# Re-timing the sparse-token expert rows: the u-row dot products run on into the value phase, and the gelu, weighting and row fetches move to match

A Trainium2 kernel in raw Bass, reviewed for correctness before it was run.

## The reference

~~~python
import math
import jax, jax.numpy as jnp
from jax import lax
import numpy as np
D_MODEL = 1024
BATCH = 1
SEQ = 512
DEPTH = 1
CHUNK = 64
D_MIX = D_MODEL
S5_WIDTH = 512
S5_GROUP = 16
S5_GROUPS = S5_WIDTH // S5_GROUP
S5_STATE = 64
S5_DT_MIN = 1e-3
S5_DT_MAX = 1e-1
MLA_WIDTH = D_MIX - S5_WIDTH
MLA_HEADS = 8
MLA_NOPE = 64
MLA_ROPE = 32
MLA_V = MLA_WIDTH // MLA_HEADS
Q_LORA = 384
KV_LORA = 256
ROPE_THETA = 10000.0
Q_BLOCK = 128
D_IN = S5_WIDTH + Q_LORA + KV_LORA + MLA_ROPE
PEER_HEADS = 8
PEER_NKEYS = 128
PEER_EXPERTS = PEER_NKEYS * PEER_NKEYS
PEER_QDIM = 256
PEER_HALF = PEER_QDIM // 2
PEER_TOPK = 16
PEER_BLOCK = 128
DEEPNORM_ALPHA = (2.0 * DEPTH) ** 0.25
DEEPNORM_BETA = (8.0 * DEPTH) ** -0.25
NORM_EPS = 1e-6
MASK_VALUE = -1e30
kernel_name = "hybrid_s5_mla_peer_block"
def _layernorm(x, g, b):
    xf = x.astype(jnp.float32)
    mu = jnp.mean(xf, axis=-1, keepdims=True)
    var = jnp.mean(jnp.square(xf - mu), axis=-1, keepdims=True)
    y = (xf - mu) * lax.rsqrt(var + NORM_EPS) * g.astype(jnp.float32) + b.astype(jnp.float32)
    return y.astype(x.dtype)
def _rmsnorm(x, g):
    xf = x.astype(jnp.float32)
    y = xf * lax.rsqrt(jnp.mean(xf * xf, axis=-1, keepdims=True) + NORM_EPS) * g.astype(jnp.float32)
    return y.astype(x.dtype)
def _rope_angles(positions):
    inv_freq = ROPE_THETA ** (-jnp.arange(0, MLA_ROPE, 2, dtype=jnp.float32) / MLA_ROPE)
    ang = positions.astype(jnp.float32)[..., None] * inv_freq
    return jnp.cos(ang), jnp.sin(ang)
def _apply_rope(x, cos, sin):
    x1, x2 = jnp.split(x, 2, axis=-1)
    cos = cos.astype(x.dtype)
    sin = sin.astype(x.dtype)
    return jnp.concatenate([x1 * cos - x2 * sin, x2 * cos + x1 * sin], axis=-1)
def _complex_affine_combine(left, right):
    a1r, a1i, b1r, b1i = left
    a2r, a2i, b2r, b2i = right
    ar = a2r * a1r - a2i * a1i
    ai = a2r * a1i + a2i * a1r
    br = a2r * b1r - a2i * b1i + b2r
    bi = a2r * b1i + a2i * b1r + b2i
    return (ar, ai, br, bi)
def _s5_mixer(u, lam_re, lam_im, log_dt, b_re, b_im, c_re, c_im, d, w_glu, b_glu):
    bsz, L, _ = u.shape
    ug = u.reshape(bsz, L, S5_GROUPS, S5_GROUP)
    dt = jnp.exp(log_dt)[:, None]
    mag = jnp.exp(lam_re * dt)
    ab_re = mag * jnp.cos(lam_im * dt)
    ab_im = mag * jnp.sin(lam_im * dt)
    den = lam_re * lam_re + lam_im * lam_im
    nr = ab_re - 1.0
    coef_re = (nr * lam_re + ab_im * lam_im) / den
    coef_im = (ab_im * lam_re - nr * lam_im) / den
    bb_re = coef_re[..., None] * b_re - coef_im[..., None] * b_im
    bb_im = coef_re[..., None] * b_im + coef_im[..., None] * b_re
    bu_re = jnp.einsum('blgh,gph->blgp', ug, bb_re)
    bu_im = jnp.einsum('blgh,gph->blgp', ug, bb_im)
    a_re = jnp.broadcast_to(ab_re, (1, L) + ab_re.shape)
    a_im = jnp.broadcast_to(ab_im, (1, L) + ab_im.shape)
    _, _, s_re, s_im = lax.associative_scan(_complex_affine_combine, (a_re, a_im, bu_re, bu_im), axis=1)
    y = jnp.einsum('blgp,ghp->blgh', s_re, c_re) - jnp.einsum('blgp,ghp->blgh', s_im, c_im)
    y = y.reshape(bsz, L, S5_WIDTH) + d * u
    y = jax.nn.gelu(y)
    return y * jax.nn.sigmoid(y @ w_glu + b_glu)
def _mla_mixer(cq, ckv, kr, cos, sin, q_norm, w_uq, kv_norm, w_ukv):
    bsz, L, _ = cq.shape
    q = (_rmsnorm(cq, q_norm) @ w_uq).reshape(bsz, L, MLA_HEADS, MLA_NOPE + MLA_ROPE)
    q_nope = q[..., :MLA_NOPE]
    q_pe = _apply_rope(q[..., MLA_NOPE:], cos[:, :, None, :], sin[:, :, None, :])
    kv = (_rmsnorm(ckv, kv_norm) @ w_ukv).reshape(bsz, L, MLA_HEADS, MLA_NOPE + MLA_V)
    k_nope = kv[..., :MLA_NOPE]
    v = kv[..., MLA_NOPE:]
    k_pe = _apply_rope(kr, cos, sin)
    scale = (MLA_NOPE + MLA_ROPE) ** -0.5
    n_blk = L // Q_BLOCK
    k_chunk = jnp.arange(L) // CHUNK
    def q_block(args):
        qn, qp, blk = args
        s = jnp.einsum('bqhd,bkhd->bhqk', qn, k_nope) + jnp.einsum('bqhr,bkr->bhqk', qp, k_pe)
        s = s.astype(jnp.float32) * scale
        q_chunk = (blk * Q_BLOCK + jnp.arange(Q_BLOCK)) // CHUNK
        mask = k_chunk[None, :] <= q_chunk[:, None]
        s = jnp.where(mask[None, None], s, MASK_VALUE)
        p = jax.nn.softmax(s, axis=-1).astype(v.dtype)
        return jnp.einsum('bhqk,bkhd->bqhd', p, v)
    qn_b = q_nope.reshape(bsz, n_blk, Q_BLOCK, MLA_HEADS, MLA_NOPE).transpose(1, 0, 2, 3, 4)
    qp_b = q_pe.reshape(bsz, n_blk, Q_BLOCK, MLA_HEADS, MLA_ROPE).transpose(1, 0, 2, 3, 4)
    out = lax.map(q_block, (qn_b, qp_b, jnp.arange(n_blk)))
    return out.transpose(1, 0, 2, 3, 4).reshape(bsz, L, MLA_WIDTH)
def _peer(h, w_query, keys1, keys2, u_tab, v_tab):
    bsz, L, dm = h.shape
    hb = h.reshape((bsz * L) // PEER_BLOCK, PEER_BLOCK, dm)
    def token_block(ht):
        q = (ht @ w_query).reshape(PEER_BLOCK, PEER_HEADS, PEER_QDIM)
        s1 = jnp.einsum('thd,hkd->thk', q[..., :PEER_HALF], keys1)
        s2 = jnp.einsum('thd,hkd->thk', q[..., PEER_HALF:], keys2)
        v1, i1 = lax.top_k(s1, PEER_TOPK)
        v2, i2 = lax.top_k(s2, PEER_TOPK)
        cand = (v1[..., :, None] + v2[..., None, :]).reshape(PEER_BLOCK, PEER_HEADS, PEER_TOPK * PEER_TOPK)
        top_s, top_c = lax.top_k(cand, PEER_TOPK)
        e1 = jnp.take_along_axis(i1, top_c // PEER_TOPK, axis=-1)
        e2 = jnp.take_along_axis(i2, top_c % PEER_TOPK, axis=-1)
        expert = e1 * PEER_NKEYS + e2
        g = jax.nn.softmax(top_s.astype(jnp.float32), axis=-1).astype(ht.dtype)
        act = jax.nn.gelu(jnp.einsum('thkd,td->thk', u_tab[expert], ht))
        return jnp.einsum('thk,thkd->td', g * act, v_tab[expert])
    return lax.map(token_block, hb).reshape(bsz, L, dm)
def setup_inputs(seed: int = 0) -> dict:
    key = jax.random.key(seed)
    ks = jax.random.split(key, 40)
    nrm = jax.random.normal
    f32 = jnp.float32
    x = nrm(ks[0], (BATCH, SEQ, D_MODEL), f32)
    c = nrm(ks[1], (BATCH, D_MODEL), f32)
    offset = jax.random.randint(ks[2], (BATCH, 1), 0, 4096, dtype=jnp.int32)
    positions = (offset + jnp.arange(SEQ, dtype=jnp.int32)[None, :]).astype(jnp.int32)
    w_ada = nrm(ks[3], (DEPTH, D_MODEL, 6 * D_MODEL), f32) * (0.5 * D_MODEL ** -0.5)
    b_ada = 0.02 * nrm(ks[4], (DEPTH, 6 * D_MODEL), f32)
    w_in = nrm(ks[5], (DEPTH, D_MODEL, D_IN), f32) * D_MODEL ** -0.5
    s5_lambda_re = -0.5 + 0.01 * nrm(ks[6], (DEPTH, S5_GROUPS, S5_STATE), f32)
    s5_lambda_im = jnp.broadcast_to(math.pi * jnp.arange(S5_STATE, dtype=f32), (DEPTH, S5_GROUPS, S5_STATE)) + 0.0
    s5_log_dt = jax.random.uniform(ks[7], (DEPTH, S5_GROUPS), f32, math.log(S5_DT_MIN), math.log(S5_DT_MAX))
    s5_b_re = nrm(ks[8], (DEPTH, S5_GROUPS, S5_STATE, S5_GROUP), f32) * (2.0 * S5_GROUP) ** -0.5
    s5_b_im = nrm(ks[9], (DEPTH, S5_GROUPS, S5_STATE, S5_GROUP), f32) * (2.0 * S5_GROUP) ** -0.5
    s5_c_re = nrm(ks[10], (DEPTH, S5_GROUPS, S5_GROUP, S5_STATE), f32) * (2.0 * S5_STATE) ** -0.5
    s5_c_im = nrm(ks[11], (DEPTH, S5_GROUPS, S5_GROUP, S5_STATE), f32) * (2.0 * S5_STATE) ** -0.5
    s5_d = nrm(ks[12], (DEPTH, S5_WIDTH), f32)
    s5_w_glu = nrm(ks[13], (DEPTH, S5_WIDTH, S5_WIDTH), f32) * S5_WIDTH ** -0.5
    s5_b_glu = 0.02 * nrm(ks[14], (DEPTH, S5_WIDTH), f32)
    mla_q_norm = 1.0 + 0.02 * nrm(ks[15], (DEPTH, Q_LORA), f32)
    mla_w_uq = nrm(ks[16], (DEPTH, Q_LORA, MLA_HEADS * (MLA_NOPE + MLA_ROPE)), f32) * Q_LORA ** -0.5
    mla_kv_norm = 1.0 + 0.02 * nrm(ks[17], (DEPTH, KV_LORA), f32)
    mla_w_ukv = nrm(ks[18], (DEPTH, KV_LORA, MLA_HEADS * (MLA_NOPE + MLA_V)), f32) * KV_LORA ** -0.5
    gn_s5 = 1.0 + 0.02 * nrm(ks[19], (DEPTH, S5_WIDTH), f32)
    gn_mla = 1.0 + 0.02 * nrm(ks[20], (DEPTH, MLA_WIDTH), f32)
    w_out = nrm(ks[21], (DEPTH, D_MIX, D_MODEL), f32) * (D_MIX ** -0.5 * DEEPNORM_BETA)
    ln1_g = 1.0 + 0.02 * nrm(ks[22], (DEPTH, D_MODEL), f32)
    ln1_b = 0.02 * nrm(ks[23], (DEPTH, D_MODEL), f32)
    peer_w_query = nrm(ks[24], (DEPTH, D_MODEL, PEER_HEADS * PEER_QDIM), f32) * D_MODEL ** -0.5
    peer_keys1 = nrm(ks[25], (DEPTH, PEER_HEADS, PEER_NKEYS, PEER_HALF), f32) * PEER_HALF ** -0.5
    peer_keys2 = nrm(ks[26], (DEPTH, PEER_HEADS, PEER_NKEYS, PEER_HALF), f32) * PEER_HALF ** -0.5
    peer_u = nrm(ks[27], (DEPTH, PEER_EXPERTS, D_MODEL), f32) * D_MODEL ** -0.5
    peer_v = nrm(ks[28], (DEPTH, PEER_EXPERTS, D_MODEL), f32) * DEEPNORM_BETA
    ln2_g = 1.0 + 0.02 * nrm(ks[29], (DEPTH, D_MODEL), f32)
    ln2_b = 0.02 * nrm(ks[30], (DEPTH, D_MODEL), f32)
    return {"x": x, "c": c, "positions": positions, "w_ada": w_ada, "b_ada": b_ada, "w_in": w_in,
            "s5_lambda_re": s5_lambda_re, "s5_lambda_im": s5_lambda_im, "s5_log_dt": s5_log_dt,
            "s5_b_re": s5_b_re, "s5_b_im": s5_b_im, "s5_c_re": s5_c_re, "s5_c_im": s5_c_im,
            "s5_d": s5_d, "s5_w_glu": s5_w_glu, "s5_b_glu": s5_b_glu,
            "mla_q_norm": mla_q_norm, "mla_w_uq": mla_w_uq, "mla_kv_norm": mla_kv_norm, "mla_w_ukv": mla_w_ukv,
            "gn_s5": gn_s5, "gn_mla": gn_mla, "w_out": w_out, "ln1_g": ln1_g, "ln1_b": ln1_b,
            "peer_w_query": peer_w_query, "peer_keys1": peer_keys1, "peer_keys2": peer_keys2,
            "peer_u": peer_u, "peer_v": peer_v, "ln2_g": ln2_g, "ln2_b": ln2_b}
def reference(x, c, positions, w_ada, b_ada, w_in,
              s5_lambda_re, s5_lambda_im, s5_log_dt, s5_b_re, s5_b_im, s5_c_re, s5_c_im,
              s5_d, s5_w_glu, s5_b_glu,
              mla_q_norm, mla_w_uq, mla_kv_norm, mla_w_ukv,
              gn_s5, gn_mla, w_out, ln1_g, ln1_b,
              peer_w_query, peer_keys1, peer_keys2, peer_u, peer_v, ln2_g, ln2_b):
    cos, sin = _rope_angles(positions)
    c_act = jax.nn.silu(c)
    splits = [S5_WIDTH, S5_WIDTH + Q_LORA, S5_WIDTH + Q_LORA + KV_LORA]
    for l in range(DEPTH):
        mod = c_act @ w_ada[l] + b_ada[l]
        sh1, sc1, g1, sh2, sc2, g2 = jnp.split(mod[:, None, :], 6, axis=-1)
        h = x * (1.0 + sc1) + sh1
        proj = h @ w_in[l]
        u, cq, ckv, kr = jnp.split(proj, splits, axis=-1)
        y_s5 = _s5_mixer(u, s5_lambda_re[l], s5_lambda_im[l], s5_log_dt[l], s5_b_re[l], s5_b_im[l],
                         s5_c_re[l], s5_c_im[l], s5_d[l], s5_w_glu[l], s5_b_glu[l])
        y_mla = _mla_mixer(cq, ckv, kr, cos, sin, mla_q_norm[l], mla_w_uq[l], mla_kv_norm[l], mla_w_ukv[l])
        y_mix = jnp.concatenate([_rmsnorm(y_s5, gn_s5[l]), _rmsnorm(y_mla, gn_mla[l])], axis=-1) @ w_out[l]
        x = _layernorm(DEEPNORM_ALPHA * x + (1.0 + g1) * y_mix, ln1_g[l], ln1_b[l])
        h = x * (1.0 + sc2) + sh2
        y_ff = _peer(h, peer_w_query[l], peer_keys1[l], peer_keys2[l], peer_u[l], peer_v[l])
        x = _layernorm(DEEPNORM_ALPHA * x + (1.0 + g2) * y_ff, ln2_g[l], ln2_b[l])
    return x
_drawn_inputs = setup_inputs
def setup_inputs(seed=0):
    import zlib
    import numpy as np
    out = dict(_drawn_inputs(seed))
    spreads = {}
    factors = {'s5_lambda_re': 8.0, 's5_b_glu': 3.728, 'mla_q_norm': 3.45, 'ln2_g': 2.955, 'ln2_b': 2.768}
    for name, (base, spread) in spreads.items():
        noise = np.random.default_rng([zlib.crc32(name.encode()), seed]).standard_normal(out[name].shape)
        drawn = base * np.exp(spread * noise) if base else spread * noise
        out[name] = __import__('jax').numpy.asarray(drawn.astype(out[name].dtype))
    for name, factor in factors.items():
        out[name] = (out[name] * factor).astype(out[name].dtype)
    return out
~~~

## The kernel before

This version passed the check below.

Parts that the change does not touch are left out, as marked.

~~~python
import numpy as np
import concourse.bass as bass
from concourse import mybir
F32 = mybir.dt.float32
F32R = mybir.dt.float32r
U32 = mybir.dt.uint32
F16 = mybir.dt.float16
BF16 = mybir.dt.bfloat16
I32 = mybir.dt.int32
ACT = mybir.ActivationFunctionType
ALU = mybir.AluOpType
AXX = mybir.AxisListType.X
P = 128
KB = 1024
T = 512
TT = T // P
D = 1024
DK = D // P
S5W, GROUPS, GH, NS = 512, 32, 16, 64
SK = S5W // P
NQ = GROUPS // 2
CH = 8
NC = T // CH
QL, KVL, ROPE, NOPE, HEADS, VD = 384, 256, 32, 64, 8, 64
QK, KK = QL // P, KVL // P
D_IN = S5W + QL + KVL + ROPE
NMOD = 6 * D // P
PH, PKEYS, PTOP, PHALF = 8, 128, 16, 128
ALPHA = 2.0 ** 0.25
EPS = 1e-6
SCALE = float(NOPE + ROPE) ** -0.5
MASKED = -1e30
TWO_PI = 2.0 * np.pi
# ... lines 34 to 36 left out
ROUND = 1.5 * 2**23
SIN_MAX = 3.1415925
ROWS = [("c", 8), ("b_ada", 48), ("s5_d", 4), ("s5_b_glu", 4), ("gn_s5", 4), ("gn_mla", 4),
# ... lines 40 to 44 left out
NROWS = _n
TURNS = 6
class Plan:
    def __init__(self, nc):
        self.nc = nc
        self.u_scr = nc.dram_tensor("u_scr", (S5W, T), F32).ap()
        self.mod_scr = nc.dram_tensor("mod_scr", (2, 4, 512), F32).ap()
        self.y_scr = nc.dram_tensor("y_scr", (S5W, T), F32).ap()
        self.x1_scr = nc.dram_tensor("x1_scr", (T, D), F32).ap()
        self.g_scr = nc.dram_tensor("g_scr", (P, TD // CHK, PKEYS, CHK), F32).ap()
        self.act_scr = nc.dram_tensor("act_scr", (PKEYS, P, TD), F32).ap()
# ... lines 56 to 60 left out
    def sem(self, name):
        return self.nc.alloc_semaphore(name)
# ... lines 63 to 124 left out
def condition(nc, io, k, ps):
# ... lines 126 to 137 left out
    PART = [0, 2, 1, 3] + list(range(4, 12))
# ... lines 139 to 175 left out
    FIRST = [(k.uT[:, m], slice(m * P, (m + 1) * P), 1 + m) for m in range(SK)]
    FIRST += [(k.cqT[:, m], slice(S5W + m * P, S5W + (m + 1) * P), 5 + m) for m in range(2)]
    LATER = [(k.kr32[:, :], slice(D_IN - ROPE, D_IN), 7), (k.ckvT[:, 0], slice(S5W + QL, S5W + QL + P), 1),
# ... lines 179 to 273 left out
    def _(dve):
# ... lines 275 to 277 left out
        b_ada = k.cols[:, ROW_AT["b_ada"]:ROW_AT["b_ada"] + NMOD]
        def reduce_angle(x, r_sin, r_cos, whole, done):
            step(v.tensor_scalar(whole, x, 1.0 / TWO_PI, ROUND, ALU.mult, ALU.add))
            step(v.tensor_scalar(whole, whole, -ROUND, None, ALU.add))
# ... lines 282 to 284 left out
            step(v.scalar_tensor_tensor(r_cos, r_sin, np.pi / 2, whole, ALU.add, ALU.add))
            v.tensor_scalar(r_cos, r_cos, SIN_MAX, -SIN_MAX, ALU.min, ALU.max)
            step.tell(v.tensor_scalar(r_sin, r_sin, SIN_MAX, -SIN_MAX, ALU.min, ALU.max), done)
        def modulation(i):
            dve.wait_ge(k.mod_cols, i + 1)
# ... lines 290 to 472 left out
NOPE_AT = (slice(0, NOPE), slice(NOPE, P))
ROPE_AT = [slice(at, at + ROPE) for at in (64, 0, 96, 32)]
MASK_AT = [slice(at, at + ROPE) for at in (96, 32, 64, 0)]
def project(nc, io, k, ps):
# ... lines 477 to 533 left out
    def _(act):
# ... lines 535 to 549 left out
        for i in range(4):
            evac([(k.qh[i // 2][rows, 2 * (i % 2) + odd], ps[rows, n % 4]) for odd, rows in enumerate(NOPE_AT)], n)
            n += 1
        act.wait_ge(k.mod_tail, 1)
        for i in range(4):
            evac([(k.kh[rows, 2 * i + odd], ps[rows, n % 4]) for odd, rows in enumerate(NOPE_AT)], n)
            n += 1
        for i in range(TT):
# ... lines 558 to 560 left out
    def _(dve):
# ... lines 562 to 602 left out
        def rope_q(i):
# ... lines 604 to 607 left out
            for r in range(4):
                rows = ROPE_AT[r]
                ins = tt(k.qh[i][rows, r], q[rows], k.ropet[rows, :], ALU.add)
            step.tell(ins, k.d2_evac, 8 + 2 * i + 2, by=2)
        dve.wait_ge(k.d2_out, 1)
# ... lines 613 to 642 left out
        for r in range(4):
            rows = ROPE_AT[r]
            tt(k.kh[rows, r::4, :], k.krT[rows, 0].unsqueeze(1).broadcast_to([ROPE, 2, T]),
               k.ropet[rows, :].unsqueeze(1).broadcast_to([ROPE, 2, T]), ALU.add)
    @k.block.tensor
    def _(pe):
# ... lines 649 to 673 left out
        for j in range(8):
            part, b = j // 4, j % 4
            if j >= 4:
                pe.wait_ge(k.d2_evac, j - 3)
            elif j == 2:
                pe.wait_ge(k.modrow_ready, 1)
            for q in range(4 * b, 4 * b + 4):
# ... lines 681 to 724 left out
def attend(nc, io, k, ps):
# ... lines 726 to 729 left out
    TURN_AT = {2 + 2 * j: j for j in range(5)}
    SB = (0, 1, 2, 7)
# ... lines 732 to 795 left out
    def _(dve):
        v = nc.vector
        tt = v.tensor_tensor
        def turn_back(n):
            zr, zi, wr, wi = k.ir[:, :, 1:], k.ii[:, :, 1:], k.sct[:, 0, :, 1:], k.sct[:, 1, :, 1:]
            tc, ts = k.turn[:, 0], k.turn[:, 1]
            if n == 0:
                tt(zr, wr, tc, ALU.mult).then_inc(k.turned, 1)
            elif n == 1:
                tt(zi, wr, ts, ALU.mult).then_inc(k.turned, 1)
            elif n == 2:
                dve.wait_ge(k.turned, 2)
                tt(wr, wi, ts, ALU.mult).then_inc(k.turned, 1)
            elif n == 3:
                tt(wi, wi, tc, ALU.mult)
                dve.wait_ge(k.turned, 3)
                tt(zr, zr, wr, ALU.subtract).then_inc(k.turned, 1)
            elif n == 4:
                dve.wait_ge(k.turned, 4)
                tt(zi, zi, wi, ALU.add).then_inc(k.turned, 1)
# ... lines 816 to 837 left out
    for sem in over:
        nc.release_semaphore(sem)
# ... lines 840 to 866 left out
def mix(nc, io, k, ps):
# ... lines 868 to 877 left out
    EARLY = 3
    OB = (5, 6, 7, 0, 1, 2, 3, 4)
# ... lines 880 to 1036 left out
BIG_NEG = -3.0e38
NBLK = PKEYS
SP = P
TD = T - SP
DT = TD // P
CHK = 32
HOTS = 4
BATCH = 16
GROUPS4 = TD // HOTS
NBATCH = TD // BATCH
HOT_FROM, HOT_TO = 57, 113
SLOTS = PH * PTOP
RING = 8
W_UP = 2.0 ** 14
def place_peer(k):
    k.iota = k.sb("iota", [P, PKEYS], 3)
    k.iota16 = k.sb("iota16", [P, PTOP], 3.5)
    k.iotai = k.sb("iotai", [P, PKEYS], 4, I32)
    k.gate_sp = k.sb("gate_sp", [P, SLOTS], 2)
    k.row_at = k.sb("row_at", [P, SLOTS], 4.5, U32)
    k.dots = k.sb("dots", [P, SLOTS], 5)
    k.w_sp = k.sb("w_sp", [P, SLOTS], 5.5)
    k.h2h = k.sb("h2h", [P, DK, T], 6, F32R)
    k.h2l = k.sb("h2l", [P, DK, T], 22, F32R)
# ... lines 1061 to 1105 left out
    k.ln2_b = k.sb("ln2_b", [P, D], 26)
    k.stats2 = k.sb("stats2", [P, TT, 2, 6], 30)
    k.mv2 = k.sb("mv2", [P, TT, 2], 30.25)
    k.rstd2 = k.sb("rstd2", [P, TT], 30.5)
    k.nmu2 = k.sb("nmu2", [P, TT], 30.625)
    k.x1b = k.sb("x1b", [P, TT, D], 38)
def query(nc, io, k, ps):
    k.q_out, k.q_evac, k.h2h_done, k.h2l_done, k.iota_done = k.sems("q_out q_evac h2h_done h2l_done iota_done")
    k.wqh_done, k.wql_done = k.sems("wqh_done wql_done")
    k.s_u = [k.sem(f"s_u{i}") for i in range(4)]
    wq = k.s_wq
    mm = nc.tensor.matmul
    PAIRS = PH // 2
    k.items = [("keys", n, 0, n) for n in range(4)]
    for g in range(PAIRS):
        for i in range(4):
            k.items.append(("q", g, i, 4 + i))
            if g and i == 0:
                k.items += [("s", g - 1, t, t) for t in range(TT)]
    k.items += [("s", PAIRS - 1, t, t) for t in range(TT)]
    k.item_at = {item[:3]: n + 1 for n, item in enumerate(k.items)}
    k.items_all = len(k.items)
    @k.block.sync
    def _(sp):
        for h in range(2, PH):
            sp.wait_ge(k.wql_done, h - 1)
            load_w_q(sp, io, k, h)
        for b in range(4):
            sp.dma_start(k.u_raw[:, b], io["peer_uT"][b]).then_inc(k.s_u[b], 16)
    @k.block.gpsimd
    def _(pool):
        nc.gpsimd.iota(k.iotai[:, :], [[1, PKEYS]], base=0, channel_multiplier=0).then_inc(k.iota_done, 1)
        pool.wait_ge(k.iota_done, 1)
        nc.gpsimd.tensor_copy(k.iota[:, :], k.iotai[:, :]).then_inc(k.iota_done, 1)
        nc.gpsimd.tensor_copy(k.iota16[:, :], k.iotai[:, 0:PTOP]).then_inc(k.iota_done, 1)
        f = "p k n -> p (k n)"
        pool.wait_ge(k.s_x1out, 16 * TT)
        pool.wait_ge(k.wql_done, 1)
        for h in range(1, PH):
            pool.wait_ge(k.wqh_done, h + 1)
            nc.gpsimd.tensor_tensor(k.w_ql[:, h % 2].rearrange(f), k.w_q[:, h % 2].rearrange(f),
                                    k.w_qh[:, h % 2].bitcast(F32).rearrange(f), ALU.subtract).then_inc(k.wql_done, 1)
    @k.block.tensor
    def _(pe):
        last = {}
        pe.wait_ge(k.s_keys, 32)
        for n, (kind, g, i, b) in enumerate(k.items):
            if b in last:
                pe.wait_ge(k.q_evac, last[b])
            last[b] = n + 1
            out = ps[:, b]
            if kind == "keys":
                for j in range(4):
                    ins = nc.tensor.transpose(out[:, j * P:(j + 1) * P], k.keys[:, j % 2, 2 * g + j // 2], k.ident[:, :])
            elif kind == "q":
                h, side = 2 * g + i // 2, i % 2
                if side == 0:
                    pe.wait_ge(k.wql_done, h + 1)
                for kt in range(DK):
                    if g == 0 and i == 0:
                        pe.wait_ge(k.h2l_done, kt + 1)
                    hi, lo = (w[:, h % 2, kt, side * PHALF:(side + 1) * PHALF] for w in (k.w_qh, k.w_ql))
                    mm(out, hi, k.h2h[:, kt], start=(kt == 0), stop=False)
                    mm(out, hi, k.h2l[:, kt], start=False, stop=False)
                    ins = mm(out, lo, k.h2h[:, kt], start=False, stop=(kt == DK - 1))
            else:
                pe.wait_ge(k.q_evac, k.item_at["q", g, 3])
                for j in range(4):
                    ins = mm(out[:, j * PKEYS:(j + 1) * PKEYS], k.qT[:, g % 2, j, i * P:(i + 1) * P],
                             k.keysT[:, 2 * g + j // 2, j % 2], start=True, stop=True)
            ins.then_inc(k.q_out, 1)
    @k.block.scalar
    def _(act):
        def split_high(h):
            act.wait_ge(wq[h % 2], 16 * (h // 2 + 1))
            if h >= 2:
                act.wait_ge(k.q_out, k.item_at["q", h // 2 - 1, 2 * (h % 2) + 1])
            nc.scalar.activation(k.w_qh[:, h % 2].rearrange("p k n -> p (k n)"), k.w_q[:, h % 2].rearrange("p k n -> p (k n)"),
                                 ACT.Copy).then_inc(k.wqh_done, 1)
        split_high(0)
        for kt in range(DK):
            nc.scalar.activation(k.h2h[:, kt], k.h2T[:, kt], ACT.Copy).then_inc(k.h2h_done, 1)
        split_high(1)
        act.wait_ge(k.s_x1out, 16 * TT)
        for n, (kind, g, i, b) in enumerate(k.items):
            act.wait_ge(k.q_out, n + 1)
            if kind == "keys":
                dst = k.keysT[:, 2 * g:2 * g + 2].rearrange("p a b c -> p (a b c)")
            elif kind == "q":
                dst = k.qT[:, g % 2, i]
            else:
                dst = k.s_all[:, i, 2 * g:2 * g + 2].rearrange("p a b c -> p (a b c)")
            nc.scalar.activation(dst, ps[:, b], ACT.Copy).then_inc(k.q_evac, 1)
            if kind == "q" and i % 2 == 1 and 2 * g + i // 2 + 2 < PH:
                split_high(2 * g + i // 2 + 2)
    @k.block.vector
    def _(dve):
        f = "p k n -> p (k n)"
        dve.wait_ge(k.wqh_done, 1)
        dve.wait_ge(k.s_x1out, 16 * TT)
        nc.vector.tensor_tensor(k.w_ql[:, 0].rearrange(f), k.w_q[:, 0].rearrange(f),
                                k.w_qh[:, 0].bitcast(F32).rearrange(f), ALU.subtract).then_inc(k.wql_done, 1)
        for kt in range(DK):
            dve.wait_ge(k.h2h_done, kt + 1)
            nc.vector.tensor_tensor(k.h2l[:, kt], k.h2T[:, kt], k.h2h[:, kt].bitcast(F32), ALU.subtract).then_inc(k.h2l_done, 1)
def row_steps():
    steps = [[] for _ in range(2 * NBLK)]
    for j in range(2 * SLOTS):
        if j < 33:
            at = 8 + 1.3 * j
        elif j < 105:
            at = 53 + (j - 33) * 0.777
        elif j < SLOTS:
            at = 109 + (j - 105) * 0.5
        else:
            at = NBLK + 1 + (j - SLOTS) * 0.875
        steps[int(at)].append(j)
    return steps
def experts(nc, io, k, ps, out):
    k.uth_done, k.utl_done, k.act_out, k.gelu_done = k.sems("uth_done utl_done act_out gelu_done")
    k.w_done, k.wh_done, k.wl_done, k.vh_done, k.vl_done = k.sems("w_done wh_done wl_done vh_done vl_done")
    k.y_mm, k.y_done = k.sems("y_mm y_done")
    k.route_ready, k.rt_out, k.rt_evac, k.exp6_in, k.exp6_done = k.sems("route_ready rt_out rt_evac exp6_in exp6_done")
    k.hot_ready, k.eq_ready, k.hot1h_done, k.g_out, k.g_evac = k.sems("hot_ready eq_ready hot1h_done g_out g_evac")
    s_gate2 = k.sem("s_gate2")
    k.h_sp, k.rows_at, k.row_used, k.gelu_sp, k.w_sp_ready = k.sems("h_sp rows_at row_used gelu_sp w_sp_ready")
    k.s_x1b, k.s_ln2, k.s_out, k.y_norm, k.y_ready = k.sems("s_x1b s_ln2 s_out y_norm y_ready")
    k.nmu2_ready, k.y_gain, k.y_last, k.y_turned = k.sems("nmu2_ready y_gain y_last y_turned")
    act_stored = [k.sem(f"s_act_stored{i}") for i in range(2)]
    g_stored = [k.sem(f"s_g_stored{i}") for i in range(2)]
    a_loaded = [k.sem(f"s_a_in{i}") for i in range(2)]
    g_loaded = [k.sem(f"s_g_in{i}") for i in range(2)]
    v_in = [k.sem(f"s_v_in{i}") for i in range(4)]
    row_in = [k.sem(f"s_row_in{i}") for i in range(RING)]
    mm = nc.tensor.matmul
    NCH = TD // CHK
    PER_CH = CHK // HOTS
    PER_BATCH = BATCH // HOTS
    def block_of(n):
        return HOT_FROM + n * (HOT_TO - HOT_FROM) // GROUPS4
    GROUPS_AT = {}
    for n in range(GROUPS4):
        GROUPS_AT.setdefault(block_of(n), []).append(n)
    STORE_AT = {block_of(PER_CH * ch + PER_CH - 1) + 2: ch for ch in range(NCH)}
    HOT1H_AT = {}
    for m in range(NBATCH):
        for half in range(2):
            HOT1H_AT.setdefault(block_of(PER_BATCH * m) - 2 + half, []).append((m, half))
    LAST4 = NBLK - 4
    SP_GELU, SP_WEIGH = 4, 6
    f3 = "p k n -> p (k n)"
    BANK = dict(zip([(t, half) for t in range(DT) for half in range(2)], (4, 5, 6, 7, 2, 3)))
    y_sp = ps[:, 0:2].rearrange("p a n -> p (a n)")
    y_at = [ps[:, a:a + 2].rearrange("p a n -> p (a n)") for a in (0, 4, 6, 2)]
    e1_at = [ps[:, 6, t * P:(t + 1) * P] for t in range(DT)]
    e2_at = [ps[:, 6, TD:512], ps[:, 7, 0:P], ps[:, 7, P:2 * P]]
    w_low = [ps[:, 7, 2 * P:3 * P], ps[:, 7, 3 * P:4 * P], k.wTl[:, :]]
    u_rows, v_rows = io["peer_u"][0], io["peer_v"][0]
    ROWS_AT = row_steps()
    @k.block.sync
    def _(sp):
        def load_u(b):
            sp.wait_ge(k.utl_done, b - 3)
            sp.dma_start(k.u_raw[:, b % 4], io["peer_uT"][b]).then_inc(k.s_u[b % 4], 16)
        def store_acts(p):
            sp.wait_ge(k.gelu_done, 2 * p + 2)
            sp.dma_start(k.act_scr[2 * p:2 * p + 2].rearrange("e p t -> p e t"),
                         k.acts[:, 2 * (p % 2):2 * (p % 2) + 2]).then_inc(act_stored[p % 2], 16)
        def store_g(ch):
            sp.wait_ge(k.g_evac, PER_CH * (ch + 1))
            sp.dma_start(k.g_scr[:, ch], k.stage[:, ch % 2]).then_inc(g_stored[ch % 2], 16)
        def load_v(n):
            if n >= 4:
                sp.wait_ge(k.vl_done, n - 3)
            sp.dma_start(k.v_raw[:, n % 4], io["peer_v"][0][n * P:(n + 1) * P, :]).then_inc(v_in[n % 4], 16)
        def load_g(q):
            sp.dma_start(k.g_in[:, q % 2].rearrange("p c e t -> p c (e t)"),
                         k.g_scr[:, :, 4 * q:4 * q + 4].rearrange("p c e t -> p c (e t)")).then_inc(g_loaded[q % 2], 16)
        def load_a(p):
            if p >= 2:
                sp.wait_ge(k.w_done, 2 * p - 2)
                if p % 2 and p < NBLK // 2 - 1:
                    load_g((p + 1) // 2)
            sp.wait_ge(act_stored[p % 2], 16 * (p // 2 + 1))
            sp.dma_start(k.a_in[:, p % 2], k.act_scr[2 * p:2 * p + 2].rearrange("e p t -> p e t")).then_inc(a_loaded[p % 2], 16)
        for b in range(NBLK):
            if b + 4 < NBLK:
                load_u(b + 4)
            if b % 2 and b < NBLK - 1:
                store_acts(b // 2)
            if b in STORE_AT:
                store_g(STORE_AT[b])
            if b == NBLK - 6:
                sp.wait_ge(k.g_out, GROUPS4)
                load_v(0)
                load_v(1)
            if b == NBLK - 5:
                for c in range(2):
                    sp.wait_ge(g_stored[c], 16 * (NCH // 2))
                load_g(0)
                load_a(0)
                load_v(2)
                load_a(1)
                load_v(3)
                load_g(1)
        def load_vector(dst, src, sem):
            sp.dma_start(dst[:, :], bass.AP(src.tensor, src.offset, [[0, P], [1, D]])).then_inc(sem, 16)
        for p in range(2, NBLK // 2):
            load_a(p)
            load_v(2 * p)
            load_v(2 * p + 1)
            if p == 2:
                store_acts(NBLK // 2 - 1)
            elif p == 16:
                load_vector(k.gate2, k.mod_scr[1, 2:4].rearrange("g n -> (g n)"), s_gate2)
            elif p == 20:
                sp.wait_ge(k.act_out, NBLK)
                load_vector(k.ln2_g, io["ln2_g"], k.s_ln2)
            elif p == 24:
                load_vector(k.ln2_b, io["ln2_b"], k.s_ln2)
                sp.wait_ge(k.s_x1out, 16 * TT)
            elif p >= 28 and p % 4 == 0 and p < 28 + 4 * TT:
                t = p // 4 - 7
                sp.dma_start(k.x1b[:, t], k.x1_scr[t * P:(t + 1) * P, :]).then_inc(k.s_x1b, 16)
        for t in range(TT - 1):
            sp.wait_ge(k.y_ready, t + 1)
            sp.dma_start(out[0, t * P:(t + 1) * P, :], k.y[:, t, :]).then_inc(k.s_out, 16)
        for half in range(2):
            cols = slice(half * 512, (half + 1) * 512)
            sp.wait_ge(k.y_last, half + 1)
            sp.dma_start(out[0, T - P:T, cols], k.y[:, TT - 1, cols]).then_inc(k.s_out, 16)
        sp.wait_ge(k.s_out, 16 * (TT + 1))
    @k.block.gpsimd
    def _(pool):
        tt = nc.gpsimd.tensor_tensor
        def fetch_rows(j):
            if j == 0:
                pool.wait_ge(k.rows_at, 1)
            if j >= RING:
                pool.wait_ge(k.row_used, j - RING + 1)
            table, slot = (u_rows, j) if j < SLOTS else (v_rows, j - SLOTS)
            nc.gpsimd.indirect_dma_start(k.ring[j % RING][:, :], None, table,
                                         bass.IndirectOffsetOnAxis(ap=k.row_at[:, slot:slot + 1], axis=0)).then_inc(row_in[j % RING], 16)
        pool.wait_ge(k.h2l_done, DK)
        for b in range(NBLK):
            pool.wait_ge(k.uth_done, b + 1)
            tt(k.utl[b % 3][:, :, :].rearrange(f3), k.u_raw[:, b % 4].rearrange(f3),
               k.uth[b % 3][:, :, :].bitcast(F32).rearrange(f3), ALU.subtract).then_inc(k.utl_done, 1)
            for j in ROWS_AT[b]:
                fetch_rows(j)
        for n in range(NBLK):
            pool.wait_ge(k.vh_done, n + 1)
            tt(k.vl[:, n % 4], k.v_raw[:, n % 4], k.vh[:, n % 4].bitcast(F32), ALU.subtract).then_inc(k.vl_done, 1)
            for j in ROWS_AT[NBLK + n]:
                fetch_rows(j)
        pool.wait_ge(k.s_ln2, 32)
        for t in range(TT - 1):
            pool.wait_ge(k.y_norm, t + 1)
            tt(k.y[:, t], k.y[:, t], k.ln2_g[:, :], ALU.mult).then_inc(k.y_gain, 1)
            pool.wait_ge(k.y_gain, t + 1)
            tt(k.y[:, t], k.y[:, t], k.ln2_b[:, :], ALU.add).then_inc(k.y_ready, 1)
    @k.block.scalar
    def _(act):
# ... lines 1369 to 1410 left out
        EXP_AT = {5: 0, 12: 1, 30: 2, 49: 3}
# ... lines 1412 to 1430 left out
        for n in range(4, NBLK):
            split_v_high(n)
            split_w_high(n)
            if n == SP_GELU:
                act.wait_ge(k.row_used, SLOTS)
                nc.scalar.activation(k.w_sp[:, :], k.dots[:, :], ACT.Gelu_apprx_tanh).then_inc(k.gelu_sp, 1)
        for t in range(TT):
# ... lines 1438 to 1518 left out
    def _(dve):
        v = nc.vector
        tt = v.tensor_tensor
        step = k.dve_steps.on(dve)
        done = {"rows": 0}
        idxf = ps[:, 5, 0:P].rearrange("p (h c) -> p h c", h=PH)
        cab = ps[:, 5, P:3 * P].bitcast(U32).rearrange("p (d c) -> p d c", d=2)
        iota16, best, gsum = ps[:, 5, 3 * P:3 * P + PTOP], ps[:, 5, 3 * P + 16:3 * P + 24], ps[:, 5, 3 * P + 24:3 * P + 32]
        def use_row():
            j = done["rows"]
            done["rows"] += 1
            dve.wait_ge(row_in[j % RING], 16 * (j // RING + 1))
            row = k.ring[j % RING][:, :]
            if j < SLOTS:
                if j >= 2:
                    dve.wait_ge(k.row_used, j - 1)
                ins = v.tensor_tensor_reduce(out=k.junk[j % 2][:, :], in0=row, in1=y_sp, scale=1.0, scalar=0.0,
                                             op0=ALU.mult, op1=ALU.add, accum_out=k.dots[:, j:j + 1])
            else:
                w = k.w_sp[:, j - SLOTS:j - SLOTS + 1]
                dve.wait_ge(k.row_used, j)
                if j == SLOTS:
                    ins = v.tensor_scalar(y_sp, row, w, None, ALU.mult)
                else:
                    ins = v.scalar_tensor_tensor(y_sp, row, w, y_sp, ALU.mult, ALU.add)
            ins.then_inc(k.row_used, 1)
        def use_rows(n):
            for _ in range(n):
                use_row()
        def topk(it, j):
# ... lines 1549 to 1578 left out
                v.max_index(topc[h][:, 0:8], tops[h][:, 0:8], cands[h])
            for h in two:
                ins = v.match_replace(k.cand2[:, h], tops[h][:, 0:8], cands[h], BIG_NEG)
            step(ins)
            for h in two:
                ins = v.max(tops[h][:, 8:16], k.cand2[:, h])
            step(ins)
            for h in two:
                ins = v.max_index(topc[h][:, 8:16], tops[h][:, 8:16], k.cand2[:, h])
            step(ins)
        def routing(it, rows):
            tops = k.tops[:, it % 2]
            step(v.tensor_copy(best, tops[:, :, 0]))
            tt(tops, tops, best.unsqueeze(2).broadcast_to([P, PH, PTOP]), ALU.subtract).then_inc(k.exp6_in, 1)
            use_rows(rows[0])
            c = k.topc[:, it % 2].rearrange("p h c -> p (h c)")
            v.tensor_scalar(cab[:, 0], c, 4, None, ALU.logical_shift_right)
            step(v.tensor_scalar(cab[:, 1], c, PTOP - 1, None, ALU.bitwise_and))
            step(v.tensor_copy(k.cabf[:, :, :], cab))
            for side in range(2):
                e3 = k.eq[:, :, :]
                e4 = e3.rearrange("p (h c) a -> p h c a", h=PH)
                v.tensor_copy(idxf, k.idx[:, it % 2, :, side, :])
                step(tt(e3, k.cabf[:, side].unsqueeze(2).broadcast_to([P, PH * PTOP, PTOP]),
                        iota16.unsqueeze(1).broadcast_to([P, PH * PTOP, PTOP]), ALU.is_equal))
                step(tt(e4, e4, idxf.unsqueeze(2).broadcast_to([P, PH, PTOP, PTOP]), ALU.mult))
                ins = v.tensor_reduce(k.route[:, it, side], e3, AXX, ALU.add)
                if side == 0 or it == 0:
                    step(ins)
                if side == 0:
                    use_rows(rows[1])
                elif it:
                    ins.then_inc(k.route_ready, 1)
            if it == 0:
                v.scalar_tensor_tensor(k.row_at[:, :], k.route[:, 0, 0], float(PKEYS), k.route[:, 0, 1],
                                       ALU.mult, ALU.add).then_inc(k.rows_at, 1)
            dve.wait_ge(k.exp6_done, it + 1)
            step(v.tensor_reduce(gsum, tops, AXX, ALU.add))
            step(v.reciprocal(gsum, gsum))
            gate = k.route[:, it, 2] if it else k.gate_sp[:, :]
            ins = tt(gate.rearrange("p (h c) -> p h c", h=PH), tops,
                     gsum.unsqueeze(2).broadcast_to([P, PH, PTOP]), ALU.mult)
            if it:
                ins.then_inc(k.route_ready, 1)
                dve.wait_ge(k.route_ready, 2 * it)
            else:
                step(ins)
        def hots(m):
            t, i = divmod(m * BATCH, P)
            at = slice(i, i + BATCH)
            if m >= 2:
                dve.wait_ge(k.g_out, (m - 1) * PER_BATCH)
                dve.wait_ge(k.hot_ready, m - 1)
            iota, eq = k.iota_b[:, :, :], k.hot_eq[m % 2][:, :, :]
            e1, e2, wl = (a[t][:, at].unsqueeze(2).broadcast_to([P, BATCH, PKEYS]) for a in (e1_at, e2_at, w_low))
            tt(eq, iota, e1, ALU.is_equal).then_inc(k.eq_ready, 1)
            tt(k.hot2[m % 2][:, :, :], iota, e2, ALU.is_equal)
            dve.wait_ge(k.eq_ready, m + 1)
            tt(k.hot1l[m % 2][:, :, :], eq, wl, ALU.mult).then_inc(k.hot_ready, 1)
        def weight(n):
            p, q = n // 2, n // 4
            if n % 2 == 0:
                dve.wait_ge(a_loaded[p % 2], 16 * (p // 2 + 1))
            if n % 4 == 0:
                dve.wait_ge(g_loaded[q % 2], 16 * (q // 2 + 1))
            if n >= 2:
                dve.wait_ge(k.wl_done, n - 1)
            tt(k.w_f[:, n % 2].rearrange("p (c t) -> p c t", t=CHK), k.a_in[:, p % 2, n % 2].rearrange("p (c t) -> p c t", t=CHK),
               k.g_in[:, q % 2, :, n % 4], ALU.mult).then_inc(k.w_done, 1)
        def split_w_low(n):
            dve.wait_ge(k.wh_done, n + 1)
            tt(k.wl[n % 4][:, :], k.w_f[:, n % 2], k.wh[n % 4][:, :].bitcast(F32), ALU.subtract).then_inc(k.wl_done, 1)
        def add_skip(t, half):
            cols = slice(half * 512, (half + 1) * 512)
            y = y_at[t][:, cols]
            if t:
                dve.wait_ge(k.y_done, 2 * t - 1 + half)
            step(tt(y, y, k.gate2[:, cols], ALU.mult))
            step(v.scalar_tensor_tensor(y, k.x1b[:, t, cols], ALPHA, y, ALU.mult, ALU.add))
            step(v.bn_stats(k.stats2[:, t, half], y))
        def centre(t):
            step.tell(v.bn_aggr(k.mv2[:, t], k.stats2[:, t].rearrange("p a b -> p (a b)")), k.rt1, TT + t + 1)
        def normal(t):
            dve.wait_ge(k.ln_sq, TT + t + 1)
            step(v.reciprocal(k.rstd2[:, t:t + 1], k.rstd2[:, t:t + 1]))
            v.tensor_scalar(k.nmu2[:, t:t + 1], k.mv2[:, t, 0:1], k.rstd2[:, t:t + 1], -1.0, ALU.mult, ALU.mult).then_inc(k.nmu2_ready, 1)
        for j in range(3):
            topk(0, j)
            topk(1, j)
        topk(0, 3)
        dve.wait_ge(k.q_evac, k.items_all)
        dve.wait_ge(k.iota_done, 3)
        v.tensor_copy(iota16, k.iota16[:, :])
        routing(0, (0, 0))
        dve.wait_ge(k.h_sp, 1)
        topk(1, 3)
        routing(1, (2, 2))
        for it, rows in ((2, (3, 3, 3, 0, 3, 3)), (3, (3, 3, 2, 0, 3, 3))):
            for j in range(4):
                topk(it, j)
                use_rows(rows[j])
            routing(it, rows[4:])
        v.tensor_copy(k.iota_b[:, :, :], k.iota[:, :].unsqueeze(1).broadcast_to([P, BATCH, PKEYS]))
        dve.wait_ge(k.rt_evac, 1)
        for t in range(DT):
            at = slice(t * P, (t + 1) * P)
            ins = tt(w_low[t], k.wT[:, at], k.wTh[:, at], ALU.subtract)
        step(ins)
        for m in range(NBATCH):
            hots(m)
            use_rows(3)
        use_rows(SLOTS - done["rows"])
        weight(0)
        for n in range(1, NBLK):
            weight(n)
            split_w_low(n - 1)
            if n == SP_WEIGH:
                dve.wait_ge(k.gelu_sp, 1)
                tt(k.w_sp[:, :], k.w_sp[:, :], k.gate_sp[:, :], ALU.mult).then_inc(k.w_sp_ready, 1)
                dve.wait_ge(k.w_sp_ready, 1)
            if n >= SP_WEIGH:
                use_rows(min(SLOTS, (n - SP_WEIGH + 1) * 8 // 7) + SLOTS - done["rows"])
            if n == NBLK - 3:
                dve.wait_ge(k.row_used, 2 * SLOTS)
                dve.wait_ge(s_gate2, 16)
                dve.wait_ge(k.s_x1b, 16 * TT)
                dve.wait_ge(k.s_ln2, 32)
            if n >= NBLK - 2:
                add_skip(0, n - NBLK + 2)
        split_w_low(NBLK - 1)
        centre(0)
        for t in range(1, TT):
            add_skip(t, 0)
            normal(t - 1)
            add_skip(t, 1)
            centre(t)
        last = TT - 1
        y = y_at[last]
        v.scalar_tensor_tensor(y, y, k.mv2[:, last, 0:1], k.ln2_g[:, :], ALU.subtract, ALU.mult).then_inc(k.y_turned, 1)
        dve.wait_ge(k.ln_sq, TT + last + 1)
        step(v.reciprocal(k.rstd2[:, last:], k.rstd2[:, last:]))
        dve.wait_ge(k.y_turned, 1)
        for half in range(2):
            cols = slice(half * 512, (half + 1) * 512)
            v.scalar_tensor_tensor(k.y[:, last, cols], y[:, cols], k.rstd2[:, last:], k.ln2_b[:, cols],
                                   ALU.mult, ALU.add).then_inc(k.y_last, 1)
def build(nc, io, out):
    k = Plan(nc)
    for f in (place, place_attention, place_mix, place_peer, place_values):
        f(k)
    ps = nc.alloc_psum_tensor("ps", [P, 8, 512], F32)
    parts = [lambda: condition(nc, io, k, ps), lambda: project(nc, io, k, ps), lambda: attend(nc, io, k, ps),
             lambda: mix(nc, io, k, ps), lambda: query(nc, io, k, ps), lambda: experts(nc, io, k, ps, out)]
    for stage in (parts[0:1], parts[1:2], parts[2:3], parts[3:4], parts[4:6]):
        with nc.Block() as block:
            k.block = block
            for part in stage:
                part()
    return k, ps
_INS = ["x", "positions", "w_ada", "w_in", "s5_w_glu", "mla_w_uq", "mla_w_ukv", "w_out", "ln1_g", "ln1_b",
        "peer_w_query", "peer_keys1", "peer_keys2", "peer_u", "peer_v", "ln2_g", "ln2_b"]
def rope_rows():
    inv = np.float32(10000.0) ** (-np.arange(0, ROPE, 2, dtype=np.float32) / np.float32(ROPE))
    sign = np.repeat(np.array([-1.0, 1.0], np.float32), ROPE // 2)
    first = np.repeat(np.array([1.0, 0.0], np.float32), P // 2)
    return np.stack([np.tile(inv, 8), np.tile(sign, 4), first, np.ones(P, np.float32)], 1).astype(np.float32)
def by_column(inputs):
    cols = [np.asarray(inputs[name]).reshape(-1, P).T for name, _ in ROWS]
    cols.append(np.repeat(np.asarray(inputs["s5_log_dt"]).reshape(NQ, 2).T, NS, axis=0))
    return np.ascontiguousarray(np.concatenate(cols, axis=1))
def by_state(pair, order):
    halves = [np.asarray(a)[0].reshape(NQ, 2, *a.shape[2:]).transpose(order).reshape(P, NQ, GH) for a in pair]
    return np.ascontiguousarray(np.stack(halves, axis=1))
def mask_rows():
    rows = np.zeros((2, ROPE, T), np.float32)
    for r in range(TT):
        rows[0, r, r * P:r * P + P // 2] = 1.0
        rows[1, r, r * P + P // 2:(r + 1) * P] = MASKED
    return rows
def by_block(u):
    return np.ascontiguousarray(u[0].reshape(PKEYS, PKEYS, DK, P).transpose(0, 3, 2, 1))
def kernel(**inputs):
    import concourse.bacc as bacc
    from concourse.bass_utils import run_bass_kernel_spmd as run
    nc = bacc.Bacc("TRN2", target_bir_lowering=False, num_devices=1)
    arrays, io = {}, {}
    for name in _INS + ["b_ada", "rope_rows", "mask_rows", "xT", "cols", "s5_b", "s5_c"]:
        if name == "rope_rows":
            a = rope_rows()
        elif name == "mask_rows":
            a = mask_rows()
        elif name == "xT":
            a = np.ascontiguousarray(np.asarray(inputs["x"])[0].reshape(T, DK, P).transpose(2, 1, 0))
        elif name == "cols":
            a = by_column(inputs)
        elif name == "s5_b":
            a = by_state((inputs["s5_b_re"], inputs["s5_b_im"]), (1, 2, 0, 3))
        elif name == "s5_c":
            a = by_state((inputs["s5_c_re"], inputs["s5_c_im"]), (1, 3, 0, 2))
        elif name == "peer_u":
            a = np.ascontiguousarray(inputs[name])
            blocks = by_block(inputs[name])
            arrays["in_peer_uT"] = blocks
            io["peer_uT"] = nc.dram_tensor("in_peer_uT", blocks.shape, F32, kind="ExternalInput").ap()
        else:
            a = np.ascontiguousarray(inputs[name])
        arrays["in_" + name] = a
        io[name] = nc.dram_tensor("in_" + name, a.shape, mybir.dt.from_np(a.dtype), kind="ExternalInput").ap()
    out = nc.dram_tensor("out", (1, T, D), F32, kind="ExternalOutput").ap()
    build(nc, io, out)
    return run(nc, [arrays], core_ids=[0]).results[0]["out"]
~~~

## The change

The 128 gathered u rows of the sparse token tile were all reduced to dot products on the Vector engine before `weight(0)`, which held up the start of the value phase. The change takes two rows per hot batch instead of three, then 25 rows, and spreads the last 22 over the first value blocks, two per block. The gelu and the gating of the sparse weights move to value blocks 14 and 15. The GpSimd fetch schedule in `row_steps` is stretched so that each row still arrives a little before its use.

~~~diff
--- before.py
+++ after.py
@@ -1212,14 +1212,14 @@
     steps = [[] for _ in range(2 * NBLK)]
     for j in range(2 * SLOTS):
         if j < 33:
             at = 8 + 1.3 * j
-        elif j < 105:
-            at = 53 + (j - 33) * 0.777
+        elif j < 81:
+            at = 53 + (j - 33) * 1.166
         elif j < SLOTS:
-            at = 109 + (j - 105) * 0.5
+            at = 109 + (j - 81) * 0.6
         else:
-            at = NBLK + 1 + (j - SLOTS) * 0.875
+            at = NBLK + 11 + (j - SLOTS) * 0.86
         steps[int(at)].append(j)
     return steps
 def experts(nc, io, k, ps, out):
     k.uth_done, k.utl_done, k.act_out, k.gelu_done = k.sems("uth_done utl_done act_out gelu_done")
@@ -1251,9 +1251,9 @@
     for m in range(NBATCH):
         for half in range(2):
             HOT1H_AT.setdefault(block_of(PER_BATCH * m) - 2 + half, []).append((m, half))
     LAST4 = NBLK - 4
-    SP_GELU, SP_WEIGH = 4, 6
+    DOTS_END, SP_GELU, SP_WEIGH = 13, 14, 15
     f3 = "p k n -> p (k n)"
     BANK = dict(zip([(t, half) for t in range(DT) for half in range(2)], (4, 5, 6, 7, 2, 3)))
     y_sp = ps[:, 0:2].rearrange("p a n -> p (a n)")
     y_at = [ps[:, a:a + 2].rearrange("p a n -> p (a n)") for a in (0, 4, 6, 2)]
@@ -1685,15 +1685,17 @@
             ins = tt(w_low[t], k.wT[:, at], k.wTh[:, at], ALU.subtract)
         step(ins)
         for m in range(NBATCH):
             hots(m)
-            use_rows(3)
-        use_rows(SLOTS - done["rows"])
+            use_rows(2)
+        use_rows(25)
         weight(0)
         for n in range(1, NBLK):
             weight(n)
             split_w_low(n - 1)
-            if n == SP_WEIGH:
+            if n < DOTS_END:
+                use_rows(min(2, SLOTS - done["rows"]))
+            elif n == SP_WEIGH:
                 dve.wait_ge(k.gelu_sp, 1)
                 tt(k.w_sp[:, :], k.w_sp[:, :], k.gate_sp[:, :], ALU.mult).then_inc(k.w_sp_ready, 1)
                 dve.wait_ge(k.w_sp_ready, 1)
             if n >= SP_WEIGH:
~~~

## The check

The check is the build for the chip, then a run in the instruction-level simulator with its race detector on. The run must end, and the outputs must be finite and agree with the reference within bounds. The ways it can end:

A. it passes
B. a data race: two accesses to the same memory (SBUF, PSUM or DRAM) that nothing orders, a PSUM bank conflict among them
C. a semaphore race: a wait that different increments can meet, or an increment or clear that is not ordered with a wait and can change what the wait sees
D. deadlock or hang: instructions wait on each other for ever, whether the build finds the cycle, the simulator stops, or the run times out
E. NaN or inf turns up in an output or on the way
F. wrong values: finite, but they differ from the reference by more than the check allows
G. a read of memory that was never written or still holds another tile's data, or an access out of bounds
H. the build refuses the kernel: no space, an operand or instruction that the hardware rules do not allow, or a check of the builder such as low-precision accumulation
I. the chip stops the program with an error

## The review, before the run

**Counts of u rows.** Before the hot batches, `routing` and the `rows` tuples use 0 + 4 + 15 + 14 = 33 rows. The 24 batches with `use_rows(2)` bring that to 81, and `use_rows(25)` to 106. In the value loop `use_rows(min(2, SLOTS - done["rows"]))` adds 22 over n = 1..11, which makes 128; n = 12 adds none. All dots are therefore issued before `SP_GELU` = 14, where the Scalar engine waits for `row_used >= SLOTS`. Safe.

**Fetch schedule.** Row 80 falls at block 107, row 81 at 109 and row 127 at int(136.6) = 136, which is value step 8. Row 128 falls at step 11 and row 255 at int(120.2), step 120. Every index is below 256.

**Ring back-pressure, u rows.** The fetch of j waits for `row_used >= j - 7`. Value block n uses rows up to 105 + 2n, fetched at about step 1.2n − 4.6, earlier than n. Row 128 at step 11 needs 121 rows used, which happens at n = 8. In the hot phase, two rows per batch at 1.166 blocks per row keep the old pace of about 2.33 blocks per batch. No cycle found.

**Ring back-pressure, v rows.** Row 255 at step 120 needs 248 uses, reached at n = 119. That block needs nothing from a later GpSimd step. Safe.

**PSUM and SBUF.** `y_sp` is banks 0 and 1, while `BANK` names 4, 5, 6, 7, 2, 3, so late dots do not meet the value accumulators. `k.dots` is read only after the wait for 128, and `w_sp` only after `gelu_sp`. `k.junk` is now written during the value phase, and its placement is in lines left out. The old code already ran dots while `load_v`, `load_g` and `load_a` were in flight, so an overlap with those buffers is unlikely. An overlap with `wh`, `wl` or `w_f` cannot be excluded from the visible text.

**Counts of v rows: the place that deserves the least trust.** The value loop asks for

`use_rows(min(SLOTS, (n - SP_WEIGH + 1) * 8 // 7) + SLOTS - done["rows"])`

and the same trip then does

`if n == NBLK - 3: dve.wait_ge(k.row_used, 2 * SLOTS)`.

NBLK − 3 is 125. With the old `SP_WEIGH` = 6 the product is 120 * 8 // 7 = 137, clipped to 128, so 256 uses had been issued before the wait.

With `SP_WEIGH` = 15 it is 111 * 8 // 7 = 888 // 7 = 126. Only 128 + 126 = 254 increments of `row_used` have been issued when the wait for 256 is reached. The target of 128 is first met at n = 126 (112 * 8 // 7 = 128).

The visible increment of `row_used` is the one in `use_row`, on this same Vector queue. The ring waits (`j - RING + 1`) and the gelu wait (`SLOTS`) fit only if it counts uses exactly. The Vector engine runs its stream in order, so the last two rows sit behind a wait that only they can satisfy. The fetches of rows 254 and 255 do not help, since they only fill the ring.

The Vector engine stops at n = 125. `weight(126)` never raises `w_done`, so the Scalar engine's high split of the weights, the last matmuls and the output stores wait for ever. The wait is there to close the accumulation into `y_sp` before `add_skip(0, ...)`. The 8/7 rate and this fixed block did not move when the start moved nine blocks later. A steeper rate, or a wait at n = 126 after its rows, would have been needed.

**Numerics.** The order of rows, the operands and the dtypes are unchanged.

Chances: A 3, B 5, C 1, D 88, E 0.5, F 1, G 1, H 0.5, I 0.
Forecast: D.

## The result

The version deadlocked.

~~~text
DeadlockException: Deadlock detected!
simulate(): machine quiescent with 6 timeline(s) still parked — deadlock:
  core 0 I-14552: parked on SemWait { wait: SyncWait { sync_type: semaphore, id: 224, ant_name: Some("wl_done"), wait_mode: sem_ge_imm, wait_value: Some(126), wait_reg: None }, receive_overhead_ns: 12 }
  core 0 I-16906: parked on SemWait { wait: SyncWait { sync_type: semaphore, id: 242, ant_name: Some("row_used"), wait_mode: sem_ge_imm, wait_value: Some(256), wait_reg: None }, receive_overhead_ns: 11 }
  core 0 I-4113: parked on SemWait { wait: SyncWait { sync_type: semaphore, id: 249, ant_name: Some("y_ready"), wait_mode: sem_ge_imm, wait_value: Some(1), wait_reg: None }, receive_overhead_ns: 0 }
  core 0 I-5654: parked on SemWait { wait: SyncWait { sync_type: semaphore, id: 225, ant_name: Some("vh_done"), wait_mode: sem_ge_imm, wait_value: Some(128), wait_reg: None }, receive_overhead_ns: 35 }
  core 0 I-5656: parked on DeviceAcquire { device: Engine { engine: Pool, component: WAIT_STAGE }, role: OTHER, parts: DeviceParts { mask: 65535, mode: 0 } }
  core 0 I-7769: parked on SemWait { wait: SyncWait { sync_type: semaphore, id: 222, ant_name: Some("w_done"), wait_mode: sem_ge_imm, wait_value: Some(127), wait_reg: None }, receive_overhead_ns: 4 }
  Core 0: DVE waits for an instruction of its own.
  Core 0: DVE is stuck at I-16906 (EventSemaphore, just before kernel.py:1646): row_used (Sem242) is 254 and must be >= 256. DVE I-16914 (TensorScalarPtr, kernel.py:1543) would add 1, but comes 6 instructions after this wait, on the same engine; 1 more instruction would add to it.
  Core 0: ACT is stuck at I-7769 (EventSemaphore, just before kernel.py:1369): w_done (Sem222) is 126 and must be >= 127. DVE I-16909 (TensorTensor, kernel.py:1646) would add 1, but comes 3 instructions after I-16906, where DVE is stuck; 1 more instruction would add to it.
  Core 0: PE is stuck at I-14552 (EventSemaphore, just before kernel.py:1474): wl_done (Sem224) is 125 and must be >= 126. DVE I-16911 (TensorTensor, kernel.py:1650) would add 1, but comes 4 instructions after I-16906, where DVE is stuck; 2 more instructions would add to it.
  Core 0: PL is stuck at I-5654 (TensorTensor, kernel.py:1358): vh_done (Sem225) is 127 and must be >= 128. ACT I-7773 (Activation, kernel.py:1369) would add 1, but comes 3 instructions after I-7769, where ACT is stuck.
[cut]
~~~

## The repair

A later version passed the same check. Against the failing version:

~~~diff
--- before.py
+++ after.py
@@ -1212,19 +1212,19 @@
     steps = [[] for _ in range(2 * NBLK)]
     for j in range(2 * SLOTS):
         if j < 33:
             at = 8 + 1.3 * j
         elif j < 81:
             at = 53 + (j - 33) * 1.166
         elif j < SLOTS:
             at = 109 + (j - 81) * 0.6
         else:
-            at = NBLK + 11 + (j - SLOTS) * 0.86
+            at = NBLK + 11 + (j - SLOTS) * 0.82
         steps[int(at)].append(j)
     return steps
 def experts(nc, io, k, ps, out):
     k.uth_done, k.utl_done, k.act_out, k.gelu_done = k.sems("uth_done utl_done act_out gelu_done")
     k.w_done, k.wh_done, k.wl_done, k.vh_done, k.vl_done = k.sems("w_done wh_done wl_done vh_done vl_done")
     k.y_mm, k.y_done = k.sems("y_mm y_done")
     k.route_ready, k.rt_out, k.rt_evac, k.exp6_in, k.exp6_done = k.sems("route_ready rt_out rt_evac exp6_in exp6_done")
     k.hot_ready, k.eq_ready, k.hot1h_done, k.g_out, k.g_evac = k.sems("hot_ready eq_ready hot1h_done g_out g_evac")
     s_gate2 = k.sem("s_gate2")
@@ -1693,19 +1693,19 @@
             weight(n)
             split_w_low(n - 1)
             if n < DOTS_END:
                 use_rows(min(2, SLOTS - done["rows"]))
             elif n == SP_WEIGH:
                 dve.wait_ge(k.gelu_sp, 1)
                 tt(k.w_sp[:, :], k.w_sp[:, :], k.gate_sp[:, :], ALU.mult).then_inc(k.w_sp_ready, 1)
                 dve.wait_ge(k.w_sp_ready, 1)
             if n >= SP_WEIGH:
-                use_rows(min(SLOTS, (n - SP_WEIGH + 1) * 8 // 7) + SLOTS - done["rows"])
+                use_rows(min(SLOTS, (n - SP_WEIGH + 1) * 6 // 5) + SLOTS - done["rows"])
             if n == NBLK - 3:
                 dve.wait_ge(k.row_used, 2 * SLOTS)
                 dve.wait_ge(s_gate2, 16)
                 dve.wait_ge(k.s_x1b, 16 * TT)
                 dve.wait_ge(k.s_ln2, 32)
             if n >= NBLK - 2:
                 add_skip(0, n - NBLK + 2)
         split_w_low(NBLK - 1)
         centre(0)
~~~

## Which parts matter

Each of these was run through the same check:

- only the part of the repair at lines 1221 to 1221 (from `at = NBLK + 11 + (j - SLOTS) * 0.86`) of the failing version: deadlocked, as before
- only the part of the repair at lines 1702 to 1702 (from `use_rows(min(SLOTS, (n - SP_WEIGH + 1) * 8 // 7) + SLOTS - done["rows"`) of the failing version: passed the check

## Why

**Where the wait and its increments stand.** In trip n of the value loop, Vector issues `weight(n)`, `split_w_low(n - 1)`, the v-row uses, and then, in one trip only, a fixed wait:

`use_rows(min(SLOTS, (n - SP_WEIGH + 1) * 8 // 7) + SLOTS - done["rows"])`
`if n == NBLK - 3:`
`dve.wait_ge(k.row_used, 2 * SLOTS)`

`NBLK` is 128, so the wait closes trip 125 and asks for 256. After each trip from `SP_WEIGH` on, the v-row uses issued equal `min(128, (n - SP_WEIGH + 1) * 8 // 7)`, on top of 128 u-row uses.

- Before the change, `SP_WEIGH` was 6. Trip 125 gives 120 * 8 // 7 = 137, clipped to 128, so 256 uses precede the wait.
- After the change, `SP_WEIGH` is 15. Trip 125 gives 111 * 8 // 7 = 126, so only 254 uses precede it. The last two belong to trip 126 (112 * 8 // 7 = 128).

In code order, the wait at the end of trip 125 comes first. Trip 126 follows, with `weight(126)`, `split_w_low(125)` and then the two missing uses. All of it is on Vector's one in-order stream, so Vector waits for its own later instructions. The tool says so: "row_used (Sem242) is 254 and must be >= 256", with the adder at line 1543 "6 instructions after this wait, on the same engine".

**The other parked engines follow from this.**

- `w_done` is 126, from `weight(0)` to `weight(125)`. Scalar needs 127.
- `wl_done` is 125, from `split_w_low(0)` to `split_w_low(124)`. The tensor engine needs 126.
- Pool needs `vh_done` 128 at its last value block. That increment comes after Scalar's stuck point.
- Sync needs `y_ready` 1, which Pool raises only after its value loop.

Fetches are not the obstacle. Row 255 is issued at Pool's value step 120, and Pool is already at its last step, 127.

**The repair.** The line that matters is the rate, `(n - SP_WEIGH + 1) * 6 // 5`. It reaches 107 * 6 // 5 = 128 at n = 121, so all 256 uses are issued four trips before the wait. Alone, this line passed the check. It is a cure: the wait keeps its target and its place ahead of `add_skip(0, ...)`, and its increments now precede it.

The other line, 0.86 changed to 0.82 in `row_steps`, does not touch the count. Alone, it deadlocked as before. It only moves the fetches earlier: row 255 goes from step 120 to step 115. With the faster rate and the old slope, row 255 is fetched at step 120 and used in trip 121, which is still in time.

The rest of the change stays in the passing version: the stretched u-row schedule, `DOTS_END`, and the gelu and gating at 14 and 15. So running the dots during the value phase is not the fault.

**Not run.** By the arithmetic, `SP_WEIGH` = 14 with the old rate would just reach 112 * 8 // 7 = 128 at trip 125. Moving the wait to trip 126, after its rows and before `add_skip(0, 0)`, should also break the cycle. The evidence does not settle whether 0.82 improves the timing.

## On a chip

It would hang on a chip as well. The wait precedes its own last increments on one engine, and the Trainium skill's page "Debugging Trainium Hangs" lists an unsatisfiable set of semaphore waits as a cause of kernel hangs. This rests on that page and on the code's order; no chip run is shown.

## The review in hindsight

The review was right, and the deciding step was to put numbers into the rate at the one trip that carries the fixed wait: "111 * 8 // 7 = 888 // 7 = 126". It then compared 254 issued uses with the target of 256 and found the missing two in trip 126. The tool reported the same 254, on the same engine.

The old figure, 120 * 8 // 7 = 137, showed that the earlier version had spare uses which the later start consumed. The ring count for row 255, 248 uses reached at n = 119, had already ruled out the ring as the holder, and the review noted that the fetches of rows 254 and 255 could not raise `row_used`. The forecast chain through `w_done`, the Scalar engine and the stores matches the parked list.

One doubt was left open: whether `k.junk`, written in the value phase, could overlap `wh`, `wl` or `w_f`. The repaired version still runs those dots there and passed with the race detector on. No real flaw.

## What to carry to other kernels

When a change delays the start of work that is paced per loop trip, recompute how much has been issued by every wait pinned to a fixed trip. Do it with the integer formula at that exact trip: here the spare in a clipped `min` had hidden how little room there was. If a wait and its increments sit on the same in-order engine, all the increments it counts must come before it in code order, and retiming the producers of the data does not help.
